# A change to a kernel

A Trainium2 kernel in Tile. Each change is traced through the code before it is run; then its result is given, and at the end why.

## The inputs

From the reference program:

~~~python
D_MODEL = 1024
BATCH = 1
SEQ = 1024
DEPTH = 1
CHUNK = 64
BAND_CHUNKS = 9
ATTN_HEADS = 8
HEAD_DIM = 64
ATTN_WIDTH = ATTN_HEADS * HEAD_DIM
POOL_WINDOWS = (2, 4, 8, 16)
POOL_GROUPS = len(POOL_WINDOWS)
POOL_WIDTH = D_MODEL // 2
POOL_GROUP_DIM = POOL_WIDTH // POOL_GROUPS
MAX_REL_DIST = 256
N_REL = 2 * MAX_REL_DIST + 1
D_FF = 2816
CONV_WIDTH = 3
N_BRANCH = 2
IN_WIDTH = 3 * ATTN_WIDTH + POOL_WIDTH + N_BRANCH * D_MODEL
EPS = 1e-6
kernel_name = "hybrid_chunk_attn_pool_sandwich"
_drawn_inputs = setup_inputs
def setup_inputs(seed: int = 0) -> dict:
    key = jax.random.key(seed)
    ks = jax.random.split(key, 20)
    f32 = jnp.float32
    def nrm(k, shape, s):
        return jax.random.normal(k, shape, f32) * s
    return {
        "x": jax.random.normal(ks[0], (BATCH, SEQ, D_MODEL), f32),
        "norm_mix_pre": 1.0 + nrm(ks[1], (DEPTH, D_MODEL), 0.05),
        "w_in": nrm(ks[2], (DEPTH, D_MODEL, IN_WIDTH), D_MODEL ** -0.5),
        "b_gate": nrm(ks[3], (DEPTH, N_BRANCH * D_MODEL), 0.01),
        "rel_bias": nrm(ks[4], (DEPTH, ATTN_HEADS, N_REL), 0.1),
        "w_attn_out": nrm(ks[5], (DEPTH, ATTN_WIDTH, D_MODEL), ATTN_WIDTH ** -0.5),
        "w_pool_group": nrm(ks[6], (DEPTH, POOL_GROUPS, POOL_GROUP_DIM, POOL_GROUP_DIM), POOL_GROUP_DIM ** -0.5),
        "pool_scale": 1.0 + nrm(ks[7], (DEPTH, POOL_WIDTH), 0.1),
        "w_pool_out": nrm(ks[8], (DEPTH, POOL_WIDTH, D_MODEL), POOL_WIDTH ** -0.5),
        "w_o": nrm(ks[9], (DEPTH, D_MODEL, D_MODEL), D_MODEL ** -0.5),
        "norm_mix_post": 1.0 + nrm(ks[10], (DEPTH, D_MODEL), 0.05),
        "norm_ffn_pre": 1.0 + nrm(ks[11], (DEPTH, D_MODEL), 0.05),
        "w_up": nrm(ks[12], (DEPTH, D_MODEL, 2 * D_FF), D_MODEL ** -0.5),
        "conv_w": nrm(ks[13], (DEPTH, CONV_WIDTH, 2 * D_FF), CONV_WIDTH ** -0.5),
        "conv_b": nrm(ks[14], (DEPTH, 2 * D_FF), 0.01),
        "w_down": nrm(ks[15], (DEPTH, D_FF, D_MODEL), D_FF ** -0.5),
        "norm_ffn_post": 1.0 + nrm(ks[16], (DEPTH, D_MODEL), 0.05),
    }
def setup_inputs(seed=0):
    import zlib
    import numpy as np
    out = dict(_drawn_inputs(seed))
    spreads = {}
    factors = {'b_gate': 8.0, 'rel_bias': 6.42, 'conv_b': 7.049}
    for name, (base, spread) in spreads.items():
        noise = np.random.default_rng([zlib.crc32(name.encode()), seed]).standard_normal(out[name].shape)
        drawn = base * np.exp(spread * noise) if base else spread * noise
        out[name] = __import__('jax').numpy.asarray(drawn.astype(out[name].dtype))
    for name, factor in factors.items():
        out[name] = (out[name] * factor).astype(out[name].dtype)
    return out
~~~

## The kernel

This version passes the check below. Parts that the changes do not touch are left out, as marked.

~~~python
from contextlib import ExitStack, nullcontext
import numpy as np
import concourse.bass as bass
import concourse.tile as tile
from concourse import mybir
from concourse._compat import with_exitstack
from concourse.masks import make_identity
F32 = mybir.dt.float32
F32R = mybir.dt.float32r
AF = mybir.ActivationFunctionType
ALU = mybir.AluOpType
PSUM = bass.MemoryType.PSUM
DRAM = bass.MemoryType.DRAM
P = 128
S = 1024
D = 1024
H = 8
DH = 64
# ... lines 19 to 22 left out
C_BGATE = 0
C_PSCALE = 16
C_CB = 20
# ... lines 26 to 28 left out
IN_PAIRS = (
# ... lines 30 to 36 left out
def trunk(ctx, tc, xn, xt, w_first, w_in, cols, gain_pre, bias, w_ao, w_pg, w_po, w_o, gains, w_up, w_dn, out):
    nc = tc.nc
    A, V, G = nc.scalar, nc.vector, nc.gpsimd
    def pool(st, name, bufs, **kw):
        if kw.get("space") is not DRAM:
            kw["reuse_waits"] = "tile"
        return st.enter_context(tc.tile_pool(name=name, bufs=bufs, **kw))
    const = pool(ctx, "const", 1)
    rawp = pool(ctx, "rawp", 6)
    wsp = pool(ctx, "wsp", 4)
    dram = ctx.enter_context(tc.tile_pool(name="dram", bufs=1, space=DRAM))
    q_d = dram.tile([4, 2, P, S], F32, name="q_d")
    k_d = dram.tile([4, 2, P, S], F32, name="k_d")
    v_d = dram.tile([4, 2, P, 1024], F32, name="v_d")
    u_d = dram.tile([4, P, S], F32, name="u_d")
    sig_d = dram.tile([16, P, S], F32, name="sig_d")
# ... lines 53 to 58 stand in the diff
    def raw_tile(name):
        return rawp.tile([P, 2048], F32, tag="raw", name=name)
    def split(hi, lo, src, eng=None):
        r = A.copy(hi, src)
        (eng or V).tensor_tensor(lo, src, hi.bitcast(F32), ALU.subtract)
        return r
    def mm3(ps, wh, wl, xh, xl, start, stop):
        n = len(wh)
        for i in range(n):
            for p, (a, b) in enumerate(((wh, xh), (wh, xl), (wl, xh))):
                nc.tensor.matmul(
                    ps, a[i], b[i],
                    start=start and i == 0 and p == 0,
                    stop=stop and i == n - 1 and p == 2,
                    skip_group_check=True,
                )
    casts = []
    def split_w(src, name, eng=None, place=None):
        if place is not None:
            wt = place()
            wh, wl = wt[:, 0], wt[:, 1]
        else:
            wh = wsp.tile([P, 4, P], F32R, tag="wh", name=f"wh_{name}")
            wl = wsp.tile([P, 4, P], F32R, tag="wl", name=f"wl_{name}")
        casts.append(split(wh, wl, src, eng))
        return wh, wl
    def half_product(raw, X, psp, name, t, tag, evict, ns=1, ws=None, place=None, eng=None):
        w = raw.rearrange("p (f q k c) -> p f q k c", f=2, q=2, k=4)
        acc = [psp.tile([P, 512], F32, tag=tag, name=f"{name}_{f}{t}") for f in range(2)]
        ws = {} if ws is None else ws
        for n in range(ns):
            c = slice(n * 512 // ns, (n + 1) * 512 // ns)
            for i in range(2):
                for f in range(2):
                    if (f, i) not in ws:
                        ws[f, i] = split_w(w[:, f, i], f"{name}_{t}{i}{f}", eng, place)
                    wh, wl = ws[f, i]
                    th, tl = X[i, t]
# ... lines 97 to 100 left out
    def operands(tp, q, X=None):
        X = X or {}
        T = {f"B{i + 1}{j + 1}": x for (i, j), x in X.items()}
        def sp(name, src, tag=None, cols=False):
            tag = tag or name
            hi = tp.tile([P, 4, 512], F32R, tag=f"{tag}h", name=f"{name}h")
# ... lines 107 to 113 left out
        def sub(o, a, b, eng):
            for c in range(2):
                s = slice(2 * c, 2 * c + 2)
                eng.tensor_tensor(o[:, s], a[:, s], b[:, s], ALU.subtract)
# ... lines 118 to 131 left out
    class Pair:
        def __init__(self, raw, T, psp, tmp, name, evict, np_=6, eng=G):
            self.early, self.seed, self.eng, self.split, self.tags = False, False, eng, {}, "mm"
            self.weights(raw)
            self.T, self.psp, self.tmp, self.name, self.evict, self.np_ = T, psp, tmp, name, evict, np_
        def weights(self, raw):
            if raw is None:
                return
            w = raw.rearrange("p (f q k c) -> p f q k c", f=2, q=2, k=4)
            self.w11, self.w12, self.w21, self.w22 = w[:, 0, 0], w[:, 0, 1], w[:, 1, 0], w[:, 1, 1]
        def st(self, n):
            return self.tmp.tile([P, 4, P], F32, tag="S", name=f"{n}_{self.name}", bufs=4)
        def pt(self, n):
            return self.tmp.tile([P, 512], F32, tag="pp", name=f"{n}_{self.name}", bufs=self.np_)
        def bank(self, n):
            return self.psp.tile([P, 512], F32, tag=n, name=f"{n}_{self.name}")
        def prep(self, n, wsrc):
            self.split[n] = split_w(wsrc, f"{n}_{self.name}")
        def prod(self, ps, wsrc, tn, start, n):
            if n not in self.split:
                self.prep(n, wsrc)
            wh, wl = self.split.pop(n)
            th, tl = self.T[tn]
            mm3(ps, [wh[:, i] for i in range(4)], [wl[:, i] for i in range(4)],
                [th[:, i] for i in range(4)], [tl[:, i] for i in range(4)], start, True)
        def first(self):
            self.s1 = self.st("s1")
            self.eng.tensor_tensor(self.s1, self.w21, self.w22, ALU.add)
        def sums(self):
            self.s2, self.s4, self.s3 = self.st("s2"), self.st("s4"), self.st("s3")
            self.eng.tensor_tensor(self.s2, self.s1, self.w11, ALU.subtract)
            self.eng.tensor_tensor(self.s4, self.w12, self.s2, ALU.subtract)
            self.eng.tensor_tensor(self.s3, self.w11, self.w21, ALU.subtract)
        def p5(self):
            self.Y = self.bank("Y")
            self.c5 = self.pt("p5")
            self.prod(self.Y, self.s1, "T1", True, "5")
            if self.early and not self.seed:
                V.tensor_tensor(self.c5, self.Y, self.c1, ALU.add)
            else:
# ... lines 172 to 177 stand in the diff
            if self.early:
                self.X = self.bank(self.tags[0])
            else:
                self.X = self.bank("X")
                self.c1 = self.pt("p1")
            self.prod(self.X, self.w11, "B11", True, "1")
            A.copy(self.c1, self.X)
        def p2(self):
            Z = self.bank(self.tags[1] if self.early else "Z")
            self.prod(Z, self.w12, "B21", True, "2")
            self.evict(0, 0, Z, self.c1)
        def p6(self):
            self.u2 = self.pt("u2")
            if self.early:
                self.X = self.bank("X")
            if self.seed:
                A.copy(self.X, self.c1)
            self.prod(self.X, self.s2, "T2", self.early and not self.seed, "6")
            if self.early and not self.seed:
                V.tensor_tensor(self.u2, self.X, self.c1, ALU.add)
            else:
                A.copy(self.u2, self.X)
        def p3(self):
            self.prod(self.Y, self.s4, "B22", False, "3")
            self.evict(0, 1, self.Y, self.u2)
        def p7(self, last):
            self.prod(self.X, self.s3, "T3", False, "7")
            if last:
                self.c7 = self.pt("p7")
                A.copy(self.c7, self.X)
            self.evict(1, 1, self.X, self.c5)
        def p4(self, last):
            X, c = (self.bank("Z"), self.c7) if last else (self.X, self.c1 if self.early and not self.seed else None)
            self.prod(X, self.w22, "T4", last, "4")
            self.evict(1, 0, X, c)
    def run_pair(pair, after, hooks=(), begun=False):
# ... lines 214 to 235 left out
    def rstd_of(r, ssq, tmp, n, off=eps):
# ... lines 237 to 240 left out
        root = A.activation(s, ssq, AF.Sqrt, scale=1.0 / D, bias=off)
        V.reciprocal(r, s)
        if n == 1:
            V.scalar_tensor_tensor(a, r, r, v, ALU.mult, ALU.mult)
        else:
            V.tensor_tensor(a, r, r, ALU.mult)
            V.tensor_tensor(a, a, v, ALU.mult)
        V.tensor_scalar(a, a, -0.5, 1.5, ALU.mult, ALU.add)
        V.tensor_tensor(r, r, a, ALU.mult)
        return root
    def transpose_to(q, src, t, ps_tile, ev="AA"):
        js = slice((t % 4) * P, (t % 4) * P + P)
        for i in range(2):
            ps = ps_tile()
            for b in range(4):
                c = (4 * i + b) * P
                nc.tensor.transpose(ps[:, b * P:(b + 1) * P], src[:, c:c + P], ident)
# ... lines 258 to 263 stand in the diff
        psp = pool(ph, "ps1", 2, space=PSUM)
        raws = {}
        def load_win(pi):
            raws[pi] = raw_tile(f"win{pi}")
            nc.sync.dma_start(raws[pi], w_in[pi])
# ... lines 269 to 287 stand in the diff
        for tag in "mYXZ":
# ... lines 289 to 331 stand in the diff
        def scales(j):
            s = slice(4 * j, 4 * j + 4)
            for t in range(4 * j, 4 * j + 4):
                A.activation(sq, xts[t], AF.Square, accum_out=ssq[:, t:t + 1])
            return rstd_of(rst[:, s], ssq[:, s], tmp, 4)
# ... lines 337 to 360 stand in the diff
                s = slice(2 * c, 2 * c + 2)
                split(hi[:, s], lo[:, s], src[:, s])
        def sub(o, a, b):
            for c in range(2):
                s = slice(2 * c, 2 * c + 2)
                V.tensor_tensor(o[:, s], a[:, s], b[:, s], ALU.subtract)
        def store_split(dst, src, eng, scale=None):
            d = tmp.tile([P, 2, 512], F32R, tag="o", bufs=4, name="hl")
            hi, lo = d[:, 0], d[:, 1]
            if scale is None:
                split(hi, lo, src)
            else:
# ... lines 373 to 418 stand in the diff
            return u
        def pooled_path(m, u):
            w = POOL_WINDOWS[m]
            src = u
            step = 1
            while step < w:
                dst = tmp.tile([P, S], F32, tag="o", bufs=4, name=f"pl{m}_{step}")
                V.tensor_copy(dst[:, :step], src[:, :step])
                V.tensor_tensor(dst[:, step:], src[:, step:], src[:, :S - step], ALU.add)
                src = dst
                step *= 2
            e = w - 1
            V.tensor_tensor(src[:, :e], src[:, :e], cv[:, C_INV:C_INV + e], ALU.mult)
            V.tensor_tensor(src[:, :e], src[:, :e], u[:, :e], ALU.subtract)
            V.scalar_tensor_tensor(src[:, e:], src[:, e:], 1.0 / w, u[:, e:], ALU.mult, ALU.subtract)
# ... lines 434 to 440 stand in the diff
            wgh = out_tile(f"wgh{m}", F32R)[:, :P]
            wgl = out_tile(f"wgl{m}", F32R)[:, :P]
            split(wgh, wgl, wg)
            for j in range(2):
                s = slice(512 * j, 512 * j + 512)
                ps = psp.tile([P, 512], F32, tag="m", name=f"mxp{m}")
                mm3(ps, [wgh], [wgl], [hi[:, s]], [lo[:, s]], True, True)
# ... lines 448 to 599 stand in the diff
    atl = ap_.tile([P, 4, S], F32R, name="atl")
    wrp = pool(atp, "wrp", 2, side="right")
    def load_block(wsrc, m, name):
        wr = wrp.tile([P, 4, P], F32, tag="wr", name=f"wr_{name}{m}")
        nc.sync.dma_start(wr, wsrc[m])
        return wr
    def out_block(wr, m, xh, xl, ps_tile, name, eng=None):
        wh, wl = split_w(wr, f"{name}{m}", eng)
        r = []
        for j in range(2):
            s = slice(512 * j, 512 * j + 512)
            ps = ps_tile(s)
            mm3(ps, [wh[:, i] for i in range(4)], [wl[:, i] for i in range(4)],
                [xh[:, i, s] for i in range(4)], [xl[:, i, s] for i in range(4)], True, True)
            r.append((s, ps))
        return r
    yas = {}
    def load_ya(m):
        st = wrp.tile([P, 2, S], F32, tag="ya", name=f"ya{m}", bufs=3)
        nc.sync.dma_start(st[:, 0], sig_d[m])
        nc.sync.dma_start(st[:, 1], tb_d[m])
        yas[m] = st[:, 0], st[:, 1], load_block(w_ao, m, "ya")
    with ExitStack() as ph:
        atn = pool(ph, "attn", 2)
# ... lines 624 to 648 stand in the diff
        def load_yb(m):
            if 2 < m < 8:
                load_wy(m)
            sg = atn.tile([P, S], F32, tag="sg", name=f"sgb{m}")
            nc.sync.dma_start(sg, sig_d[8 + m])
            ybs[m] = sg
        def scores(h, J):
            qs, kh, kl, bt = heads[h]
# ... lines 657 to 717 left out
        def values_of(h, J):
# ... lines 719 to 725 left out
            for s in slots:
                kb = 2 * J - 4 + s
# ... lines 728 to 740 left out
        def yb_units():
            for m in range(8):
                sg = ybs[m]
                wh, wl = first_yb[m] if m < 2 else split_w(wys[m], f"yb{m}", V)
                for j in range(2):
                    s = slice(512 * j, 512 * j + 512)
                    ps = psf.tile([P, 512], F32, tag="f" if m == 0 and j else "yb", name="ybp")
                    for i in (0, 2):
                        mm3(ps, [wh[:, k] for k in (i, i + 1)], [wl[:, k] for k in (i, i + 1)],
                            [mx[0][i // 2][:, k, s] for k in range(2)],
                            [mx[1][i // 2][:, k, s] for k in range(2)],
                            i == 0, i == 2)
                        if i == 2:
                            V.tensor_tensor(sg[:, s], ps, sg[:, s], ALU.mult)
                            if j:
                                nc.sync.dma_start(tb_d[m], sg)
                                if m < 6:
# ... lines 758 to 768 stand in the diff
        for i in range(2):
            pth = atn.tile([P, 6, 256], F32R, name=f"pth{i}", bufs=1)
            ptl = atn.tile([P, 6, 256], F32R, name=f"ptl{i}", bufs=1)
            for t in (pth, ptl):
                G.memset(t[:, 0, 128:256].bitcast(F32), 0.0)
                G.memset(t[:, 5, 0:128].bitcast(F32), 0.0)
            PT.append((pth, ptl))
        units = yb_units()
        NU = [2, 2, 0, 1, 0, 1, 1, 2] + [0, 1, 1, 2] * 5 + [0, 1, 1, 1, 1, 1]
        steps = [(h, J) for h in range(H) for J in range(4)]
        for i in range(len(steps) + 2):
            if 0 < i < len(steps):
                h, J = steps[i]
                if J == 0 and 0 < h < 7:
                    load_head(h + 1)
# ... lines 784 to 787 left out
            if i == 1:
                with tc.issue_after(last["pst"].ins):
                    for _ in range(NU[i]):
# ... lines 791 to 793 left out
            if i == 0:
                with tc.issue_after(last["pst"].ins):
                    for _ in range(NU[i]):
                        next(units)
            elif i > 1:
                for _ in range(NU[i]):
                    next(units, None)
            if i >= 2:
                values_of(*steps[i - 2])
        load_ya(0)
# ... lines 804 to 809 stand in the diff
    mp = pool(mixp, "mixp", 1)
    mix = [[[(mp if j else home).tile([P, 4, 512], F32R, tag=f"m{i + 1}{x}", name=f"mix{j}{i}{x}")
             for i in range(2)] for x in "hl"] for j in range(2)]
    wopa = pool(mixp, "wopa", 4)
    wo = []
    def load_wo(k2):
        raw = raw_tile(f"wo{k2}")
        nc.sync.dma_start(raw.rearrange("p (k n) -> p k n", k=2),
                          w_o[2 * k2:2 * k2 + 2].rearrange("k p n -> p k n"))
        return raw
    def split_wo(raw, wop, eng=None):
        for k in range(2):
            hi = wop.tile([P, D], F32R, tag="woh", name="woh")
            lo = wop.tile([P, D], F32R, tag="wol", name="wol")
            split(hi, lo, raw[:, k * D:(k + 1) * D], eng)
            wo.append((hi, lo))
    with ExitStack() as ph:
        psy = pool(ph, "psy", 2, space=PSUM)
        wraw = []
        for m in range(8):
# ... lines 830 to 833 left out
            sg, tb, wr = yas[m]
# ... lines 835 to 849 left out
    raws = {}
    def load_wup(g):
        raws[g] = raw_tile(f"wup{g}")
# ... lines 853 to 857 left out
    with ExitStack() as ph:
        tmp = pool(ph, "tmp4", 2, side="right")
# ... lines 860 to 867 left out
            xts[t] = tmp.tile([P, D], F32, tag="xt", name=f"xt{t}", bufs=3)
# ... lines 869 to 883 left out
        def turn(t):
            transpose_to(q, xts[t], t, lambda: pst4.tile([P, 512], F32, tag="tp4", name="tp4"))
        X = {}
        def first(i):
            hi = home.tile([P, 4, 512], F32R, tag=f"m{i + 1}h", name=f"B{i + 1}1h")
            lo = home.tile([P, 4, 512], F32R, tag=f"m{i + 1}l", name=f"B{i + 1}1l")
            for c in range(4):
                split(hi[:, c], lo[:, c], q[i, 0][:, c])
            X[i, 0] = (hi, lo)
# ... lines 893 to 926 left out
    KH = NG // 2
    CH = (range(0, 4), range(4, 8), range(8, KH))
    blk = {}
    def load_chunk(name, c, place=None):
        i, j = int(name[1]) - 1, int(name[2]) - 1
        ks = CH[c]
# ... lines 933 to 944 left out
        hi, lo = split_w(src.rearrange("p (k c) -> p k c", k=4), n)
        return hi.rearrange("p k c -> p (k c)"), lo.rearrange("p k c -> p (k c)")
    with ExitStack() as ph:
        tmp = pool(ph, "tmp5", 2)
        Tp = pool(ph, "Tp5", 1)
        psp = pool(ph, "ps5", 2, space=PSUM)
# ... lines 951 to 954 left out
            def evict(f, t, ps, add):
                if g not in hus:
                    new_hu(g)
                d = hus[g][f][:, 512 * t:512 + 512 * t]
                with tc.high_priority() if (f, t) == (1, 1) else nullcontext():
                    if add is None:
                        A.copy(d, ps)
                    else:
                        added[f, t] = V.tensor_tensor(d, ps, add, ALU.add)
# ... lines 964 to 966 left out
        def operand(name, src):
            hi, lo = Tu[name] = [Tp.tile([P, 4, 512], F32R, tag=name + x, name=name + x) for x in "hl"]
            for c in range(2):
                s = slice(2 * c, 2 * c + 2)
                split(hi[:, s], lo[:, s], src[:, s])
        def sub(o, a, b):
            for c in range(2):
                s = slice(2 * c, 2 * c + 2)
                V.tensor_tensor(o[:, s], a[:, s], b[:, s], ALU.subtract)
        def ahead(g):
            p = Pair(None, Tu, psu, tmp, f"u{g}", None, 4)
            w = Tp.tile([P, 1024], F32, tag=("T3h", "T3l", "T4h")[g - 2], name=f"w12_{g}")
            nc.sync.dma_start(w, w_up[g][:, :1024])
            p.begin(w, p.pt("p1"))
            def evict(f, t, ps, add):
                d = p.pt("p2")
                V.tensor_tensor(d, ps, add, ALU.add)
                nc.sync.dma_start(e_d[0, g - 2], d)
            def first():
                p.p1()
                nc.sync.dma_start(e_d[1, g - 2], p.c1)
            def prep(n):
                with tc.high_priority():
                    p.prep(n, p.w11 if n == "1" else p.w12)
# ... lines 991 to 1013 left out
        for at, g in enumerate(seq):
# ... lines 1015 to 1121 left out
    with ExitStack() as ph:
# ... lines 1123 to 1125 left out
        def place(shape, dt, tag, name=None):
# ... lines 1127 to 1136 left out
        p1 = dn.tile([P, 4, 512], F32, name="p1")
        p7 = dn.tile([P, 4, 512], F32, name="p7")
        X = [psd.tile([P, 512], F32, name=f"X{t}") for t in range(4)]
        Y = [psd.tile([P, 512], F32, name=f"Y{t}") for t in range(4)]
# ... lines 1141 to 1149 left out
        def prod(ps, a, b, n, start, sums=(), ks=range(KH)):
# ... lines 1151 to 1226 left out
        for t in range(4):
# ... lines 1228 to 1230 left out
            V.tensor_tensor(c12[:, t], X[t], gp[:, h[1]], ALU.mult)
            if t:
                finish(t - 1, (p1[:, t - 1], c12[:, t - 1]))
        finish(3, (p1[:, 3], c12[:, 3]))
def _layout(inp):
    a = {k: np.asarray(v) for k, v in inp.items()}
    x = a["x"][0]
    r = {}
    r["xn"] = x.reshape(8, P, D)
    r["xt"] = x.reshape(2, 512, 2, 4, P).transpose(2, 0, 4, 3, 1)
    def pairs(w, pr):
        nb = w.shape[1] // P
        w = w.reshape(2, 4, P, nb, P)
        w = w[:, :, :, np.array(pr)]
        return w.transpose(3, 2, 4, 0, 1, 5).reshape(len(pr), P, 2048)
# ... lines 1246 to 1252 stand in the diff
    cw = a["conv_w"][0].reshape(3 * 44, P)
    r["cols"] = np.concatenate([
        a["b_gate"][0].reshape(16, P),
        a["pool_scale"][0].reshape(4, P), a["conv_b"][0].reshape(44, P), cw, inv], 0).T
    r["gain_pre"] = a["norm_mix_pre"][0].reshape(8, P).T
    idx = np.clip(np.arange(P)[:, None] + 512 - np.arange(640)[None, :], -256, 256) + 256
    idx[:64, 576:] = idx[64:, :64] = 513
    r["bias"] = np.pad(a["rel_bias"][0], ((0, 0), (0, 1)), constant_values=-1e30)[:, idx]
    def blocks(w):
        return w.reshape(4, P, 8, P).transpose(2, 1, 0, 3)
# ... lines 1263 to 1265 left out
    r["w_o"] = a["w_o"][0].reshape(8, P, D)
    r["gains"] = np.concatenate([a["norm_mix_pre"], a["norm_mix_post"], a["norm_ffn_pre"], a["norm_ffn_post"]], 0)
# ... lines 1268 to 1270 left out
def kernel(**inputs):
# ... lines 1272 to 1275 left out
    for name, a in _layout(inputs).items():
        arrays[f"in_{name}"] = a
        args.append(nc.dram_tensor(f"in_{name}", a.shape, mybir.dt.from_np(a.dtype),
                                   kind="ExternalInput").ap())
    args.append(nc.dram_tensor("out_0_dram", (8, P, D), F32, kind="ExternalOutput").ap())
# ... lines 1281 to 1284 left out
~~~

## The check

Each version is built for the chip and then run in the instruction-level simulator with its race detector on. The run must end, and the outputs must be finite and agree with the reference within bounds. A version can fail by a data race, a semaphore race, a deadlock, NaN or inf, wrong values, a read of memory that it has not written, or a refusal by the build. The simulator fills memory that was never written with NaN and refuses most reads of bytes that still belong to an earlier tile. Tile gives a tile its slot at its first write; tiles of one tag take their slots in the order in which the code first writes them, while other ready work may be reordered; a deadlock over slots is found when the kernel is built. The race detector takes semaphore waits and drains, with what follows from them, as order. Queue order serves between TensorE's matmuls and transposes, except in the row-tile case below; on another engine it does not order a compute instruction's write after an earlier compute instruction's read, whatever the distance. It also counts as data races, when nothing orders them, two engines on one PSUM bank and 32-partition quadrant, reads included; two matmuls from different row tiles of one tiling mode into one bank and quadrant; and two Pool instructions in which different Q7 cores both read or both write the same 16 partitions, the cores being counted from each operand's start partition. A wait on an engine's compute instruction covers its earlier compute instructions. Most reads of SBUF or PSUM bytes last written under another tensor's name are refused, padding included.

## Change 1, to the kernel above

~~~diff
--- before.py
+++ after.py
@@ -53,6 +53,7 @@
     tb_d = dram.tile([8, P, S], F32, name="tb_d")
     x1_d = dram.tile([8, P, D], F32, name="x1_d")
     g_d = dram.tile([NG, P, S], F32, name="g_d")
+    c1_d = dram.tile([16, P, 512], F32, name="c1_d")
     e_d = dram.tile([2, 3, P, 512], F32, name="e_d")
     cv = const.tile([P, NCOL], F32, name="cv")
     ident = const.tile([P, P], F32, name="ident")
@@ -172,6 +173,8 @@
                 A.copy(self.c5, self.Y)
         def begin(self, w, c1):
             self.early, self.c1 = True, c1
+            if w is None:
+                return
             w = w.rearrange("p (q k c) -> p q k c", q=2, k=4)
             self.w11, self.w12 = w[:, 0], w[:, 1]
         def p1(self):
@@ -258,6 +261,20 @@
             (A.copy if ev[i] == "A" else V.tensor_copy)(
                 q[i, t // 4][:, :, js], ps.rearrange("p (k n) -> p k n", k=4))
     mx = [[], []]
+    heads, last = {}, {}
+    hdp = ExitStack()
+    hd = pool(hdp, "heads", 1)
+    def load_head(h):
+        m, e = h // 2, h % 2
+        qk, kb = [hd.tile([P, 2, S], F32R, tag=f"h{2 * e + i}", name=f"hd{h}_{i}") for i in range(2)]
+        qs, kh, kl, bt = qk[:, 0], qk[:, 1], kb[:, 0], kb[:, 1, :640].bitcast(F32)
+        nc.sync.dma_start(qs.bitcast(F32), q_d[m].rearrange("i (r e) n -> (i r) e n", e=2)[:, e])
+        ks = k_d[m].rearrange("i (r e) n -> (i r) e n", e=2)[:, e]
+        nc.sync.dma_start(kh.bitcast(F32), ks)
+        nc.sync.dma_start(kl[0:64].bitcast(F32), ks[64:128])
+        nc.sync.dma_start(kl[64:128].bitcast(F32), ks[0:64])
+        last["load"] = nc.sync.dma_start(bt, bias[h])
+        heads[h] = qs, kh, kl, bt
     with ExitStack() as ph:
         Tp = pool(ph, "Tp1", 1)
         tmp = pool(ph, "tmp1", 2)
@@ -269,19 +286,16 @@
         def half_tile(name):
             return tmp.tile([P, 512], F32, tag="pp", bufs=6, name=name)
         def out_tile(f, dt=F32):
-            return tmp.tile([P, 512], dt, tag="hl", bufs=4, name=f)
+            return tmp.tile([P, 512], dt, tag="hl", name=f)
         def two(tag, name):
             return [Tp.tile([P, 4, 512], F32R, tag=tag + x, name=name + x) for x in "hl"]
-        XR = {(0, 0): two("T1", "XR00")}
+        XR = [[hd.tile([P, 4, 512], F32R, tag=f"h{2 * i + x}", name=f"XR{i}{x}") for x in range(2)]
+              for i in range(2)]
         xts = []
-        for n, tag in enumerate(("B11h", "B11l", "B21h", "B21l")):
+        for n, tag in enumerate(("T1h", "T1l", "T2h", "T2l")):
             x2 = Tp.tile([P, 2, D], F32, tag=tag, name=f"x{n}")
             xts += [x2[:, 0], x2[:, 1]]
-        XR[1, 0] = two("T2", "XR10")
         sq = Tp.tile([P, D], F32, tag="B22h", name="sq")
-        Tp.tile([P, D], F32, tag="B22l", name="b22l")
-        XR[0, 1] = two("T3", "XR01")
-        XR[1, 1] = two("T4", "XR11")
         wr = [raw_tile(f"wfirst{i}").rearrange("p (k n) -> p k n", k=4) for i in range(2)]
         q = {(i, j): raw_tile(f"xq{i}{j}").rearrange("p (k n) -> p k n", k=4)
              for j in range(2) for i in range(2)}
@@ -289,43 +303,47 @@
             psp.tile([P, 512], F32, tag=tag, name=f"bank{tag}")
         gn = const.tile([P, 8], F32, name="gn")
         A.dma_start(gn, gain_pre)
+        NP = len(IN_PAIRS)
+        w12 = {}
+        def load_w12(n):
+            w12[n] = tmp.tile([P, 1024], F32, tag="o", bufs=4, name=f"w12_{n}")
+            nc.sync.dma_start(w12[n], w_in[n][:, :1024])
         for c in (slice(0, 1), slice(1, 2), slice(2, 4)):
             nc.sync.dma_start(q[0, 0][:, c], xt[0, 0][:, c])
             nc.sync.dma_start(wr[0][:, c], w_first[0][:, c])
         for c in (slice(0, 2), slice(2, 4)):
             nc.sync.dma_start(q[1, 0][:, c], xt[1, 0][:, c])
             nc.sync.dma_start(wr[1][:, c], w_first[1][:, c])
+        load_w12(4)
         for n in range(4):
             nc.sync.dma_start(xts[n], xn[n])
-        for i in range(2):
-            nc.sync.dma_start(q[i, 1], xt[i, 1])
+        nc.sync.dma_start(cv, cols)
+        load_w12(5)
+        nc.sync.dma_start(q[0, 1], xt[0, 1])
+        load_w12(6)
         for n in range(4, 8):
             nc.sync.dma_start(xts[n], xn[n])
-        nc.sync.dma_start(cv, cols)
+        load_w12(7)
+        nc.sync.dma_start(q[1, 1], xt[1, 1])
         warm = const.tile([P, 1], F32, name="warm")
         G.memset(warm, 1.0)
         A.activation(warm, warm, AF.Sqrt)
         make_identity(nc, ident)
         def gain(i, k):
             return gn[:, 4 * i + k:4 * i + k + 1]
-        def split_raw(i, j, k):
-            hi, lo = XR[i, j]
-            A.activation(hi[:, k], q[i, j][:, k], AF.Identity, scale=gain(i, k))
-            V.scalar_tensor_tensor(lo[:, k], q[i, j][:, k], gain(i, k), hi[:, k].bitcast(F32),
+        def split_raw(i, k):
+            hi, lo = XR[i]
+            A.activation(hi[:, k], q[i, 0][:, k], AF.Identity, scale=gain(i, k))
+            V.scalar_tensor_tensor(lo[:, k], q[i, 0][:, k], gain(i, k), hi[:, k].bitcast(F32),
                                    ALU.mult, ALU.subtract)
-        ws, acc = {}, {}
-        def split_first(i, k):
-            place = (lambda: tmp.tile([P, 2, 4, P], F32R, tag="o", name="w0s", bufs=4)) if i == 0 else None
-            ws[i, k] = split_w(wr[i][:, k].rearrange("p (b c) -> p b c", b=4), f"first{i}{k}", None, place)
-        def bank(b, t, tag):
-            acc[b, t] = psp.tile([P, 512], F32, tag=tag, name=f"i_{b}{t}")
-        def products(bs, t, i, k):
-            wh, wl = ws[i, k]
-            th, tl = XR[i, t]
+        def products(acc, i, k):
+            place = (lambda: tmp.tile([P, 2, 4, P], F32R, tag="o", name="w0s", bufs=4)) if k < 2 and i == 0 else None
+            wh, wl = split_w(wr[i][:, k].rearrange("p (b c) -> p b c", b=4), f"first{i}{k}", None, place)
+            th, tl = XR[i]
             for p, (w, x) in enumerate(((wh, th), (wh, tl), (wl, th))):
-                for b in bs:
-                    nc.tensor.matmul(acc[b, t], w[:, b], x[:, k], start=i == k == p == 0,
-                                     stop=i == 1 and k == 3 and p == 2, skip_group_check=True)
+                for b in range(4):
+                    nc.tensor.matmul(acc[b], w[:, b], x[:, k], start=k == p == 0,
+                                     stop=k == 3 and p == 2, skip_group_check=True)
         ssq = tmp.tile([P, 8], F32, tag="ssq", name="ssq", bufs=1)
         rst = tmp.tile([P, 8], F32, tag="rst", name="rst", bufs=1)
         Rb = {}
@@ -337,24 +355,16 @@
         def spread(j):
             bc = tmp.tile([P, 4, P], F32, tag="S", name=f"bc{j}", bufs=4)
             V.tensor_copy(bc, rst[:, 4 * j:4 * j + 4].unsqueeze(2).to_broadcast([P, 4, P]))
-            ps = psp.tile([P, 512], F32, tag="m", name=f"rps{j}")
+            ps = psp.tile([P, 512], F32, tag="mX"[j == 0], name=f"rps{j}")
             for t in range(4):
                 nc.tensor.transpose(ps[:, t * P:(t + 1) * P], bc[:, t], ident)
-            Rb[j] = out_tile(f"R{j}")
+            Rb[j] = out_tile(f"R{j}") if j else tmp.tile([P, 512], F32, name="R0", bufs=1)
             A.copy(Rb[j], ps)
         def normalise(i, j):
             for k in range(4):
                 x = q[i, j][:, k]
                 V.scalar_tensor_tensor(x, x, gain(i, k), Rb[j], ALU.mult, ALU.mult)
-        def evict_first(pi, t):
-            for f in range(2):
-                b = IN_PAIRS[pi][f]
-                d = half_tile(f"d{b}_{t}")
-                V.tensor_tensor(d, acc[2 * pi + f, t], Rb[t], ALU.mult)
-                c = C_BGATE + b - 16
-                A.activation(d, d, AF.Sigmoid, bias=cv[:, c:c + 1])
-                A.dma_start(sig_d[b - 16][:, 512 * t:512 * t + 512], d)
-        T = {}
+        T = {"B11": XR[0], "B21": XR[1]}
         def operand(name, src):
             hi, lo = T[name] = two(name, name)
             for c in range(2):
@@ -373,46 +383,44 @@
                 A.activation(hi, src, AF.Copy, scale=scale)
                 V.scalar_tensor_tensor(lo, src, scale, hi.bitcast(F32), ALU.mult, ALU.subtract)
             eng.dma_start(dst.rearrange("a p n -> p a n"), d.bitcast(F32))
+        vds = []
+        def put(fb, f, t, d, src):
+            b = fb[f]
+            s = slice(512 * t, 512 * t + 512)
+            eng = G if t + f and fb == IN_PAIRS[-1] or (fb, f, t) == (IN_PAIRS[-2], 1, 0) else nc.sync
+            if b < 4:
+                store_split(q_d[b][:, :, s], d, eng, DH ** -0.5)
+            elif b < 8:
+                store_split(k_d[b - 4][:, :, s], d, eng)
+            elif b < 12:
+                vds.append((b, t, d))
+            elif b < 16:
+                nc.sync.dma_start(u_d[b - 12][:, s], d)
+            else:
+                c = C_BGATE + b - 16
+                A.activation(d, src, AF.Sigmoid, bias=cv[:, c:c + 1])
+                A.dma_start(sig_d[b - 16][:, s], d)
         def evict_in(fb):
             def evict(f, t, ps, add):
-                b = fb[f]
-                s = slice(512 * t, 512 * t + 512)
-                if 8 <= b < 12:
-                    if b not in vds:
-                        vds[b] = tmp.tile([P, S], F32, tag="o", bufs=4, name=f"vd{b}")
-                    d = vds[b][:, s]
-                else:
-                    d = half_tile(f"d{b}_{t}")
+                d = half_tile(f"d{fb[f]}_{t}")
                 if add is not None:
                     V.tensor_tensor(d, ps, add, ALU.add)
-                elif b < 16:
+                elif fb[f] < 16:
                     A.copy(d, ps)
                 if (f, t, fb) == (1, 1, IN_PAIRS[-4]):
                     A.activation(warm, d[:, :1], AF.Exp, scale=0.0)
-                eng = G if fb == IN_PAIRS[-1] or (fb, f, t) == (IN_PAIRS[-2], 1, 0) else nc.sync
-                if b < 4:
-                    store_split(q_d[b][:, :, s], d, eng, DH ** -0.5)
-                elif b < 8:
-                    store_split(k_d[b - 4][:, :, s], d, eng)
-                elif b < 12:
-                    pass
-                elif b < 16:
-                    nc.sync.dma_start(u_d[b - 12][:, s], d)
-                else:
-                    c = C_BGATE + b - 16
-                    A.activation(d, ps if add is None else d, AF.Sigmoid, bias=cv[:, c:c + 1])
-                    A.dma_start(sig_d[b - 16][:, s], d)
+                put(fb, f, t, d, ps if add is None else d)
             return evict
-        def values(b):
-            for t in range(2):
+        def values():
+            for b, t, d in vds:
                 pv = psp.tile([P, 512], F32, tag="m", name="vps")
                 for i in range(4):
-                    c = 512 * t + i * P
-                    nc.tensor.transpose(pv[:, i * P:(i + 1) * P], vds[b][:, c:c + P], ident)
+                    nc.tensor.transpose(pv[:, i * P:(i + 1) * P], d[:, i * P:(i + 1) * P], ident)
                 pv = pv.rearrange("p (k h d) -> p k h d", k=4, h=2)
                 vt = tmp.tile([P, 4, 2, 2, DH], F32R, tag="o", bufs=4, name="vt")
                 split(vt[:, :, :, 0, :], vt[:, :, :, 1, :], pv)
                 nc.sync.dma_start(v_d[b - 8, t], vt.bitcast(F32).rearrange("p k h a d -> p (k h a d)"))
+            vds.clear()
         def pooled_load(m):
             u = tmp.tile([P, S], F32, tag="o", name=f"u{m}", bufs=4)
             nc.sync.dma_start(u, u_d[m])
@@ -434,7 +442,7 @@
             hi = tmp.tile([P, S], F32R, tag="o", bufs=4, name=f"pdh{m}")
             lo = tmp.tile([P, S], F32R, tag="o", bufs=4, name=f"pdl{m}")
             split(hi, lo, src)
-            return hi, lo
+            return m, hi, lo
         def pooled_out(m, hi, lo):
             wg = tmp.tile([P, P], F32, tag="S", bufs=4, name=f"wg{m}")
             nc.sync.dma_start(wg, w_pg[m])
@@ -448,152 +456,136 @@
                 mo = half_tile(f"mo{m}")
                 A.activation(mo, ps, AF.Identity, scale=cv[:, C_PSCALE + m:C_PSCALE + m + 1])
                 split(*(mx[x][m // 2][:, m % 2, s] for x in range(2)), mo)
-        def pair_in(n, eng=G):
-            p = Pair(raws.get(n), T, psp, tmp, f"i{n}", evict_in(IN_PAIRS[n]), 6, eng or G)
-            return p
         first_yb = []
         def split_yb(m):
             wr = tmp.tile([P, 4, P], F32, tag="S", name=f"wr_yb{m}", bufs=4)
             (G if m else nc.sync).dma_start(wr, w_po[m])
             first_yb.append(split_w(wr, f"yb{m}", V))
-        vds, pd = {}, None
-        for pi, fb in enumerate(IN_PAIRS):
+        pairs = []
+        def begin(n):
+            p = Pair(None, T, psp, tmp, f"i{n}", None, 6, V if n < 3 else G)
+            p.begin(w12.get(n), half_tile(f"c1_{n}"))
+            p.seed = True
+            p.tags = ("XY", "YZ", "XZ", "Ym")[n - 4 if n < 6 else 2 + n % 2]
+            def evict(f, t, ps, add):
+                d = half_tile(f"d{IN_PAIRS[n][0]}_0")
+                V.tensor_tensor(d, ps, add, ALU.add)
+                V.tensor_tensor(d, d, Rb[0], ALU.mult)
+                put(IN_PAIRS[n], 0, 0, d, d)
+            p.evict = evict
+            pairs.append(p)
+            return p
+        def keep_p1(n):
+            A.dma_start(c1_d[n], pairs[n].c1)
+        def turn(n):
+            p = pairs[n]
+            p.weights(raws[n])
+            p.c1 = tmp.tile([P, 512], F32, tag="c1", name=f"c1b_{n}", bufs=1)
+            nc.sync.dma_start(p.c1, c1_d[n])
+            V.tensor_tensor(p.c1, p.c1, Rb[0], ALU.mult)
+            p.evict = evict_in(IN_PAIRS[n])
+            return p
+        acc = [[psp.tile([P, 512], F32, tag=tag, name=f"first{i}{b}") for b, tag in enumerate(t)]
+               for i, t in enumerate(("XXYY", "ZZmm"))]
+        with tc.manual_schedule(engines={nc.scalar.engine}):
+            for i in range(2):
+                for k in range(4):
+                    split_raw(i, k)
+                    products(acc[i], i, k)
+            for n in range(4):
+                A.copy(begin(n).c1, acc[0][n])
+            begin(4)
+            pairs[4].prep("1", pairs[4].w11)
+            pairs[4].prep("2", pairs[4].w12)
+            for n in range(4):
+                keep_p1(n)
+            scales(0)
+        pairs[4].p1()
+        keep_p1(4)
+        spread(0)
+        pairs[4].p2()
+        for n in range(4):
+            pairs[n].evict(0, 0, acc[1][n], pairs[n].c1)
+        load_win(0)
+        load_win(1)
+        extra = {
+            5: (lambda: normalise(0, 0), lambda: scales(1)),
+            6: (lambda: spread(1), lambda: normalise(0, 1)),
+            7: (lambda: sub(q[0, 0], q[0, 1], q[0, 0]),),
+            8: (lambda: operand("T1", q[0, 0]), lambda: normalise(1, 1)),
+            9: (lambda: sub(q[0, 0], q[1, 1], q[0, 0]),),
+            10: (lambda: operand("T2", q[0, 0]),),
+            11: (lambda: operand("B22", q[1, 1]),),
+            12: (lambda: normalise(1, 0), lambda: sub(q[0, 1], q[1, 1], q[0, 1])),
+            13: (lambda: operand("T3", q[0, 1]),),
+            14: (lambda: sub(q[1, 0], q[1, 0], q[0, 0]),),
+        }
+        for n in range(5, NP):
+            if n + 3 < NP:
+                load_w12(n + 3)
+            p = begin(n)
+            with tc.high_priority():
+                p.prep("1", p.w11)
+            p.p1()
+            keep_p1(n)
+            with tc.high_priority():
+                p.prep("2", p.w12)
+            p.p2()
+            values()
+            for x in extra.get(n, ()):
+                x()
+        values()
+        pair, nxt, third = turn(0), turn(1), pairs[2]
+        pair.first()
+        pair.sums()
+        with tc.high_priority():
+            pair.prep("5", pair.s1)
+            pair.prep("6", pair.s2)
+        pair.p5()
+        nxt.first()
+        with tc.high_priority():
+            nxt.prep("5", nxt.s1)
+        pair.prep("3", pair.s4)
+        nxt.p5()
+        pair.prep("7", pair.s3)
+        pair.p6()
+        nxt.sums()
+        pair.p3()
+        operand("T4", q[1, 0])
+        nxt.p6()
+        nxt.prep("3", nxt.s4)
+        nxt.p3()
+        pair.p7(False)
+        load_win(2)
+        load_win(3)
+        turn(2)
+        third.first()
+        nxt.p7(False)
+        third.sums()
+        pair.p4(False)
+        third.p5()
+        nxt.p4(False)
+        pair, pd = third, None
+        for pi in range(2, NP):
+            fb = IN_PAIRS[pi]
             for n in (pi + 1, pi + 2):
-                if n < len(IN_PAIRS) and n not in raws and pi >= 1 and (pi < 8 or n == pi + 1):
+                if n < NP and n not in raws and (pi < 9 or n == pi + 1):
                     load_win(n)
-            if pi in (9, 11):
+            if pi in (7, 11):
                 for x in range(2):
                     mx[x].append(rawp.tile([P, 2, S], F32R, tag="raw", name=f"mx{x}{pi}"))
-            u = pooled_load(pi - 8) if 8 <= pi < 12 else None
-            if pi == 0:
-                kk = [(i, k) for i in range(2) for k in range(4)]
-                for b, tag in enumerate("XXYY"):
-                    bank(b, 0, tag)
-                with tc.manual_schedule(engines={nc.scalar.engine}):
-                    for i, k in kk:
-                        split_raw(i, 0, k)
-                        split_first(i, k)
-                        if (i, k) != kk[-1]:
-                            products(range(4), 0, i, k)
-                    load_win(2)
-                    load_win(3)
-                    scales(0)
-                    for k in range(4):
-                        split_raw(0, 1, k)
-                    spread(0)
-                    products(range(4), 0, 1, 3)
-                    for k in range(4):
-                        split_raw(1, 1, k)
-                    root = scales(1)
-                for b in range(2):
-                    bank(b, 1, "Z")
-                with tc.issue_after(root.ins):
-                    evict_first(1, 0)
-                    evict_first(0, 0)
-                for i in range(2):
-                    normalise(i, 0)
-                for n, (i, k) in enumerate(kk):
-                    products(range(2), 1, i, k)
-                    if n == 4:
-                        spread(1)
-                for b in (2, 3):
-                    bank(b, 1, "Y")
-                for b in (2, 3):
-                    for i, k in kk:
-                        products((b,), 1, i, k)
-            elif pi == 1:
-                pair, nxt = pair_in(2, V), pair_in(3, V)
-                wh = []
-                for n in (4, 5):
-                    w = tmp.tile([P, 1024], F32, tag="o", bufs=4, name=f"w12_{n}")
-                    nc.sync.dma_start(w, w_in[n][:, :1024])
-                    c = out_tile(f"c1_{n}")
-                    wh.append((w, c))
-                early = []
-                for n in range(2):
-                    p = pair_in(4 + n, None if n else V)
-                    p.begin(*wh[n])
-                    early.append(p)
-                e4, e5 = early
-                operand("B11", q[0, 0])
-                pair.prep("1", pair.w11)
-                operand("B21", q[1, 0])
-                pair.p1()
-                evict_first(0, 1)
-                pair.prep("2", pair.w12)
-                pair.p2()
-                with tc.high_priority():
-                    nxt.prep("1", nxt.w11)
-                for i in range(2):
-                    normalise(i, 1)
-                nxt.p1()
-                evict_first(1, 1)
-                sub(q[0, 0], q[0, 1], q[0, 0])
-                with tc.high_priority():
-                    nxt.prep("2", nxt.w12)
-                with tc.high_priority():
-                    e4.prep("1", e4.w11)
-                nxt.p2()
-                with tc.high_priority():
-                    operand("T1", q[0, 0])
-                with tc.high_priority():
-                    e4.prep("2", e4.w12)
-                e4.p1()
-                with tc.high_priority():
-                    e5.prep("1", e5.w11)
-                e4.p2()
-                pair.first()
-                sub(q[0, 0], q[1, 1], q[0, 0])
-                with tc.high_priority():
-                    e5.prep("2", e5.w12)
-                operand("T2", q[0, 0])
-                e5.p1()
-                e5.p2()
-                pair.sums()
-                with tc.high_priority():
-                    pair.prep("5", pair.s1)
-                operand("B22", q[1, 1])
-                with tc.high_priority():
-                    pair.prep("6", pair.s2)
-                pair.p5()
-                nxt.first()
-                with tc.high_priority():
-                    nxt.prep("5", nxt.s1)
-                pair.prep("3", pair.s4)
-                sub(q[0, 1], q[1, 1], q[0, 1])
-                nxt.p5()
-                pair.prep("7", pair.s3)
-                pair.p6()
-                nxt.sums()
-                pair.p3()
-                operand("T3", q[0, 1])
-                nxt.p6()
-                nxt.prep("3", nxt.s4)
-                sub(q[1, 0], q[1, 0], q[0, 0])
-                nxt.p3()
-                operand("T4", q[1, 0])
-                pair.p7(False)
-                load_win(4)
-                e4.weights(raws[4])
-                e4.first()
-                nxt.p7(False)
-                e4.sums()
-                pair.p4(False)
-                e4.p5()
-                nxt.p4(False)
-                pair = e4
-            elif pi > 3:
-                after = e5 if pi == 4 else pair_in(pi + 1) if pi + 1 < len(IN_PAIRS) else None
-                if after is not None and after.early:
-                    after.weights(raws[pi + 1])
-                run_pair(pair, after, {"p6": lambda: split_yb(0), "p7": lambda: split_yb(1)} if after is None else (), pi < 6)
-                pair = after
-            if 7 <= pi < 9:
-                for b in IN_PAIRS[pi - 1]:
-                    values(b)
+            m = {6: 0, 8: 1, 10: 2, 12: 3}.get(pi)
+            u = None if m is None else pooled_load(m)
+            after = turn(pi + 1) if pi + 1 < NP else None
+            run_pair(pair, after,
+                     {"p6": lambda: split_yb(0), "p7": lambda: split_yb(1)} if after is None else (), True)
+            pair = after
+            values()
             if pd is not None:
-                pooled_out(pi - 9, *pd)
-            pd = pooled_path(pi - 8, u) if u is not None else None
+                pooled_out(*pd)
+            pd = None if u is None else pooled_path(m, u)
+        load_head(0)
+        load_head(1)
     atp = ExitStack()
     ap_ = pool(atp, "atp", 1, side="right")
     ath = ap_.tile([P, 4, S], F32R, name="ath")
@@ -624,25 +616,13 @@
         psS = pool(ph, "psS", 2, space=PSUM)
         psT = pool(ph, "psT", 2, space=PSUM)
         psf = pool(ph, "psf", 1, space=PSUM)
-        vvs, heads, ybs, wys, last = {}, {}, {}, {}, {}
+        vvs, ybs, wys = {}, {}, {}
         psf.tile([P, 512], F32, tag="f", name="bankf")
         def load_pair(m):
             vv = rawp.tile([P, 8, 2, 2, DH], F32R, tag="raw", name=f"vv{m}")
             nc.sync.dma_start(vv.bitcast(F32).rearrange("p (t k) h a d -> p t (k h a d)", t=2),
                               v_d[m].rearrange("t p n -> p t n"))
             vvs[m] = vv
-        def load_head(h):
-            m, e = h // 2, h % 2
-            qs, kh, kl, bt = [
-                atn.tile([P, n], t, tag=f"{x}{h % 2}", name=f"{x}{h}", bufs=1)
-                for x, n, t in (("qs", S, F32R), ("kh", S, F32R), ("kl", S, F32R), ("bt", 640, F32))]
-            nc.sync.dma_start(qs.bitcast(F32), q_d[m].rearrange("i (r e) n -> (i r) e n", e=2)[:, e])
-            ks = k_d[m].rearrange("i (r e) n -> (i r) e n", e=2)[:, e]
-            nc.sync.dma_start(kh.bitcast(F32), ks)
-            nc.sync.dma_start(kl[0:64].bitcast(F32), ks[64:128])
-            nc.sync.dma_start(kl[64:128].bitcast(F32), ks[0:64])
-            last["load"] = nc.sync.dma_start(bt, bias[h])
-            heads[h] = qs, kh, kl, bt
         def load_wy(m):
             wys[m] = atn.tile([P, 4, P], F32, tag="wy", name=f"wr_yb{m}")
             nc.sync.dma_start(wys[m], w_po[m])
@@ -758,11 +738,9 @@
                                     load_yb(m + 2)
                         yield
         with tc.high_priority():
-            load_head(0)
             load_yb(0)
             pend = {0: scores(0, 0)}
         load_pair(0)
-        load_head(1)
         load_yb(1)
         load_wy(2)
         PT = []
@@ -804,6 +782,7 @@
         load_ya(1)
         for _ in units:
             pass
+    hdp.close()
     upp = ExitStack()
     home = pool(upp, "home", 1)
     mixp = ExitStack()
@@ -1246,7 +1225,7 @@
     w_in = a["w_in"][0].copy()
     n = 8 * P
     w_in[:, :n] = w_in[:, :n].reshape(D, 8, 2, DH).transpose(0, 1, 3, 2).reshape(D, n)
-    r["w_first"] = w_in.reshape(2, 4, P, -1, P)[:, :, :, np.array(IN_PAIRS[:2]).ravel()].transpose(
+    r["w_first"] = w_in.reshape(2, 4, P, -1, P)[:, :, :, np.array(IN_PAIRS[:4])[:, 0]].transpose(
         0, 2, 1, 3, 4).reshape(2, P, 4, 512)
     r["w_in"] = pairs(w_in, IN_PAIRS)
     inv = np.broadcast_to((1.0 / np.arange(1, 17)).astype(np.float32)[:, None], (16, P))
~~~

### Trace

Step 1, the hunks in order.
- A DRAM tile `c1_d` [16, P, 512] is added.
- `begin` accepts `w is None`.
- `load_head` moves up into a pool `hd` (tags h0 to h3, one buffer, 8 KiB each). It is opened before phase 1 and closed after attention.
- `XR` moves into those tags. The `xts` tiles move to T1h, T1l, T2h, T2l. Tag "hl" drops to the pool default of 2 buffers.
- New `load_w12` writes tiles of tag "o" (bufs 4), called for 4, 5, 6, 7 among the input loads.
- `products` now makes `w0s` in tag "o" for i = 0, k < 2. `spread(0)` uses bank X, and `R0` gets its own tile.
- `put` and `values` use a list of "pp" halves.
- The pair loop is rewritten: early p1 and p2 for all 16 pairs, p1 saved in `c1_d`, `turn` reloading it in tag "c1" (bufs 1), and `seed` copied to PSUM.
- The attention phase loses its own head tiles, `hdp.close()` is added, and `w_first` takes the first blocks of pairs 0 to 3.

Step 2, space. Tp loses B11 and B21 (32 KiB) and `hd` gains 32 KiB. In tmp, "hl" loses 4 KiB while R0 and c1 gain 2 KiB each. The phase total does not change.

Step 3, layout. `np.array(IN_PAIRS[:4])[:, 0]` picks four blocks, so `w_first` is still [2, P, 4, 512]. `acc[0][n]` is w11·B11 of pair n and `acc[1][n]` is w12·B21. Their sum times `Rb[0]` is the (0,0) quarter. Consistent.

Step 4, the algebra of the seeds. `turn` multiplies c1 by `Rb[0]`. `p6` copies it into X and accumulates with start False, `p7` adds, and `p4` passes c = None, except in the last pair, where it takes a fresh bank Z and passes c7, the copy of X after `p7`. Outside the last pair X then holds c1+p6+p7+p4, and c5 holds p5 alone, added only to (1,1). The algebra is right. The Trainium skill says a ScalarE write does not set `has_written`, so the bank must already have its bits set. `rps0` is made of four transposes into an X bank. Later full 512-column products for pairs 6, 8, 10, 12 and 14 go through tag X before the first seed. With alternating slots that restores both banks; no wrong result follows from the printed lines.

Step 5, operand order. `normalise(0,0)` at n = 5, `normalise(0,1)` at 6, `sub` at 7, T1 at 8, `sub` at 9, T2 at 10, B22 at 11, T3 at 12 and 13, T4's difference at 14 and its split later. Each source is normalised before its subtraction. `R1` sits in "hl" from n = 6 until `normalise(1,1)` at 8, with no competitor before `wgh`.

Step 6, tag "c1" with one slot. `turn(1)` writes c1b_1 while c1b_0 is read last by `pair.p6`, which comes later in code. Does that block? `nxt.p5` does not read c1, and `pair.p6` needs nothing of pair 1. The DMA can be placed after that `p6`, so no cycle is shown.

Step 7, tag "pp" (6 slots). First writes: c1_0, c1_1, c1_2, c1_3, c1_4, d of pair 4, then d of pair 0. The seventh must not need c1_0, since the instruction writing it reads c1_0. `pairs[4].p2()` is coded before the loop over `pairs[n].evict`, so c1_4 and then pair 4's d are released first. With slots taken from a free pool this closes.

Step 8, tag "o" (4 slots, 4 KiB each). List the first writes in code order. The loads come first: `load_w12(4)` after the `wr[1]` loads, `load_w12(5)` after `cv`, `load_w12(6)` after `xt[0, 1]`, `load_w12(7)` after the last `xts`. Each does `nc.sync.dma_start(w12[n], w_in[n][:, :1024])` at once. That is four tiles in four slots. Next in code is `products(acc[0], 0, 0)`, whose `place` is `tmp.tile([P, 2, 4, P], F32R, tag="o", name="w0s", bufs=4)`. It is first written by `A.copy(hi, src)` in `split`. It is the fifth tile of the tag, and the k = 1 copy is the sixth.

Which release can free a slot for the fifth? w12_4 is read by `pairs[4].prep("1", pairs[4].w11)` and `pairs[4].prep("2", pairs[4].w12)`. w12_5 to w12_7 are read in the loop over n from 5 on. Nothing earlier reads any of the four.

Step 9, can `pairs[4].prep` run before the `w0s` copy? Both lie inside `with tc.manual_schedule(engines={nc.scalar.engine})`, which by its name and argument holds the ScalarE instructions to written order. `prep` calls `split_w`, whose first instruction is also `A.copy`. ScalarE order in the block is split_raw(0,0), copy to w0s for k = 0, split_raw(0,1), copy to w0s for k = 1, and so on through i = 1, then four c1 copies, then the two copies of `prep`. So the w0s copy waits for w12_4's release, and that release waits for a later ScalarE copy. The cycle has no way out.

Could w0s be given a slot before w12_6 or w12_7 take theirs? Tiles of one tag are first written in code order, so those loads come first. They depend on nothing but their inputs, so they do take the slots.

Would the pairs with n ≥ 5 release one? Their `prep` first writes `wh` and `wl` tiles, coded after those of the block, pair 4's included, and tiles of one tag are first written in code order. Besides, c1_0 = `A.copy(begin(n).c1, acc[0][n])` needs the products that need w0s. No release comes from there.

Step 10, whether the old text had the same shape. There the four `w0s` copies for i = 0 were written before w12_4 and w12_5, and were freed by matmuls. The order is now reversed, which is what makes the cycle.

Step 11, the rest briefly. `hd` tags: XR is last read by p1 and p2 of pair 15, and `load_head(0)` comes after, so the slots are free. `bt` is written over the 640 columns of its view. Pool order is last opened, first closed, on the left side. The lines of IN_PAIRS are left out, so whether `pooled_load(0)` at pi = 6 follows the store of block 12 is not shown.

Step 12, weighing. The slot cycle over tag "o" is met at the very start of the schedule and on every schedule that keeps ScalarE order in the block. The X-bank bits and the unseen block order are only possible faults and would come later. The forecast is a deadlock over slots, found when the kernel is built. The remaining doubt is how strictly `manual_schedule` holds the order.

Verdict before the run: it deadlocks (chance of passing: 10 in 100).

### Result

The version deadlocked.

~~~text
DeadlockException: Deadlock detected!
Tile w0s_163 (needed by I-164, InstTensorCopy from kernel.py::63) is waiting for a slot of tag 'o' of pool 'tmp1' (bufs=4); all of that tag's slots are held by w12_4_123, w12_5_130, w12_6_133, w12_7_139.
Tile win0_400 (needed by I-401, InstDMACopy from kernel.py::285) is waiting for a slot of tag 'raw' of pool 'rawp' (bufs=6); all of that tag's slots are held by wfirst0_101, wfirst1_102, xq00_103, xq01_105, xq10_104, xq11_106.
Tile hd0_1_2995 (needed by I-3000, InstDMACopy from kernel.py::276) is waiting for a slot of tag 'h1' of pool 'heads' (bufs=1); all of that tag's slots are held by XR01_93.
If the tiles on a line above must be live at the same time, raise bufs= for their tag or give some of them another tag.
  line 1260, in kernel: with tile.TileContext(nc) as tc:
~~~

## Trying a fix

Steps 8 and 9 already found this cycle: w0s_163 is the fifth tile of tag 'o', and w12_4 to w12_7 hold its four slots. The repair must leave two slots for the `w0s` tiles; moving the loads of w12_6 and w12_7 behind the block does so.

~~~diff
--- before.py
+++ after.py
@@ -321,8 +321,6 @@
         load_w12(5)
         nc.sync.dma_start(q[0, 1], xt[0, 1])
-        load_w12(6)
         for n in range(4, 8):
             nc.sync.dma_start(xts[n], xn[n])
-        load_w12(7)
         nc.sync.dma_start(q[1, 1], xt[1, 1])
         warm = const.tile([P, 1], F32, name="warm")
@@ -501,4 +499,6 @@
                 keep_p1(n)
             scales(0)
+        load_w12(6)
+        load_w12(7)
         pairs[4].p1()
         keep_p1(4)
~~~

The first writes of tag 'o' become w12_4, w12_5, two w0s tiles, w12_6, w12_7. Four fit at once; the matmuls on w0s free the next two, with no later ScalarE copy needed. The waiting lines for win0 and hd0_1 should go with the cycle. The remaining risk is hidden: the written bits of the seeded X banks after the rps0 transposes, and the left-out order in IN_PAIRS and run_pair. A pass is likelier than not. Chance of passing: 66 in 100.

The patched version was refused by the build.

~~~text
DOES NOT COMPILE: [INTERNAL_ERROR] [NCC_INLA001] Unhandled exception with message: === BIR verification failed ===
Reason: Instruction output is consumed by FP32r matmult I-3036 but is not rounded to FP32r
Instruction: I-3000
Opcode: DMACopy
Instruction Source: (DMACopy: I-3000)Source Kernel "kernel:"File "kernel.py",line 276
Output index: 0
Argument AP:
Access Pattern: [[2048,128],[1,640]]
Offset: 1024
Memory Location: {hd0_1_2995}@SB<0,76352>(128x8192)#Internal DebugInfo: <hd0_1_2995||[128, 2, 1024]>
[cut]
~~~

### A second try, on top of the first

The first fault is gone: the slots close, and the build now refuses something the deadlock hid. I-3000 writes [1,640] at offset 1024 into hd0_1, which is `bt`, the upper half of the F32R tile `kb`, loaded from `bias[h]`. That input is never rounded. Matmul I-3036 reads the location, likely as `kl`, whose bytes `bt` does not touch; the verifier evidently judges the whole location. The change's line `kb[:, 1, :640].bitcast(F32)` set this off; the earlier code gave `bt` its own F32 tile. The rest is cut. `bt` needs a separate tile in the same space: `kl` of both parities fills one h1 tile, and `bt` of both fills one F32 h3 tile. Head 1 has the same slip and is mended too.

~~~diff
--- before.py
+++ after.py
@@ -267,6 +267,9 @@
     def load_head(h):
         m, e = h // 2, h % 2
-        qk, kb = [hd.tile([P, 2, S], F32R, tag=f"h{2 * e + i}", name=f"hd{h}_{i}") for i in range(2)]
-        qs, kh, kl, bt = qk[:, 0], qk[:, 1], kb[:, 0], kb[:, 1, :640].bitcast(F32)
+        if h == 0:
+            last["kl"] = hd.tile([P, 2, S], F32R, tag="h1", name="kls")
+            last["bt"] = hd.tile([P, 2, 640], F32, tag="h3", name="bts")
+        qk = hd.tile([P, 2, S], F32R, tag=f"h{2 * e}", name=f"hd{h}")
+        qs, kh, kl, bt = qk[:, 0], qk[:, 1], last["kl"][:, e], last["bt"][:, e]
         nc.sync.dma_start(qs.bitcast(F32), q_d[m].rearrange("i (r e) n -> (i r) e n", e=2)[:, e])
         ks = k_d[m].rearrange("i (r e) n -> (i r) e n", e=2)[:, e]
~~~

The F32R locations now receive only `q_d` and `k_d`, which hold values stored from F32R tiles, as before the change; the bias lands in an F32 location. The four 8 KiB tags keep their size. Rewriting a half for head h + 2 now rests on tracked dependencies instead of a new slot, which Tile orders. The written bits of the X banks under the seeds have not been run yet and are the main remaining risk. Chance of passing: 70 in 100.

The patched version passed the check.

The run confirms both patches together. The first alone removed the deadlock and was then refused; the second was not tested alone, and the patched version was not run on a chip. The first try says that the repair must leave two slots for the `w0s` tiles; by the slot rule one is enough, because the matmuls of k = 0 free the first `w0s` tile without any later ScalarE copy. They cure the slot cycle and the refusal for the check. Given up: w12_6 and w12_7 are no longer loaded among the inputs, and `kl` and `bt` of both parities share one tile each. That I-3036 reads `kl` rests on left-out lines, as that try says with "likely".

## Why change 1 failed

A tag's slots are given at first write, in code order, as the check's text states.

The second rule comes from the build's message: an input such as `bias[h]` that a DMA brings unrounded into a tile that an FP32r matmul reads is refused, whichever columns of the tile it fills. The passing run bears out that unrounded bias data needs a tile apart from the matmul operand.

On a chip. The build stops while the instructions are being ordered, so no program exists and nothing reaches a chip.

The trace in hindsight. The forecast was right. Step 8 decided it by counting four w12 tiles in four slots before `w0s`; step 9 closed the cycle. Step 9 read `manual_schedule` "by its name and argument", and the doubt repeated in step 12 is settled this far: the builder found no way to run pair 4's `prep` first.

Step 11 looked at `bt` only for the columns written. It did not ask what else lives in its F32R tile, so the trace missed the fault that the build refused after the first try.

Step 11 left the block order open because `IN_PAIRS` is left out, and step 4 rested its "restores both banks" on slot alternation that no printed line shows. Both possible faults of step 12, the seeded X bank and the store before `pooled_load(0)`, stand in lines that neither patch edits, and the patched version passed the check with them in place.

To carry over. When a change moves first writes of a Tile tag ahead of others of the same tag, list that tag's first writes in the new code order against `bufs`, and check for each tile that finds no slot that some holder's last use can run without it. When it packs several operands into one tile, check also that unrounded data does not share the tile with an FP32r matmul operand.
